# A change to a kernel

A Trainium2 kernel in Tile. Each change is traced through the code before it is run; then its result is given, and at the end why.

## The inputs

From the reference program:

~~~python
D_MODEL = 1024
BATCH = 1
SEQ = 2048
DEPTH = 1
N_META = 16
D_SSM = D_MODEL // 2
D_POOL = D_MODEL - D_SSM
SSM_GROUP = 16
SSM_GROUPS = D_SSM // SSM_GROUP
SSM_STATE = 64
POOL_WINDOWS = (2, 4, 8, 16)
POOL_GROUPS = len(POOL_WINDOWS)
POOL_GROUP_DIM = D_POOL // POOL_GROUPS
D_FF = ((8 * D_MODEL // 3 + 255) // 256) * 256
STEP_MIN = 1e-3
STEP_MAX = 1e-1
EPS = 1e-6
_first_inputs = first_inputs
_narrow_inputs = first_inputs
CHUNK = 64
D_MIX = D_MODEL
D_ATT = D_MIX // 2
N_ATT_HEADS = 8
ATT_HEAD_DIM = D_ATT // N_ATT_HEADS
LEFT_CHUNKS = 8
BAND = (LEFT_CHUNKS + 1) * CHUNK
REL_CLIP = 128
D_GLA_V = D_MIX - D_ATT
N_GLA_HEADS = 4
D_GLA_K = D_GLA_V // 2
GLA_HEAD_K = D_GLA_K // N_GLA_HEADS
GLA_HEAD_V = D_GLA_V // N_GLA_HEADS
GLA_LOW_RANK = 16
GLA_TAU = 16.0
D_PLE = 256
LN_EPS = 1e-5
RMS_EPS = 1e-6
DEEPNORM_ALPHA = (2.0 * DEPTH) ** 0.25
DEEPNORM_BETA = (8.0 * DEPTH) ** -0.25
D_IN_PROJ = 4 * D_ATT + 2 * D_GLA_K + 2 * D_GLA_V + GLA_LOW_RANK
def setup_inputs(seed=0):
    out = dict(first_inputs(seed))
    for name, value in second_inputs(seed + 1).items():
        if name != "x":
            out[name + "_2"] = value
    return out
def setup_inputs(seed=0):
    import zlib
    import numpy as np
    out = dict(_drawn_inputs(seed))
    spreads = {}
    factors = {}
    for name, (base, spread) in spreads.items():
        noise = np.random.default_rng([zlib.crc32(name.encode()), seed]).standard_normal(out[name].shape)
        drawn = base * np.exp(spread * noise) if base else spread * noise
        out[name] = __import__('jax').numpy.asarray(drawn.astype(out[name].dtype))
    for name, factor in factors.items():
        out[name] = (out[name] * factor).astype(out[name].dtype)
    return out
~~~

## The kernel

This version passes the check below. Parts that the changes do not touch are left out, as marked.

~~~python
from contextlib import ExitStack
import concourse.bass as bass
import concourse.tile as tile
from concourse import mybir
F32 = mybir.dt.float32
F32R = mybir.dt.float32r
I32 = mybir.dt.int32
AF = mybir.ActivationFunctionType
ALU = mybir.AluOpType
PSUM = bass.MemoryType.PSUM
D = 1024
KT = 8
S = 2048
# ... lines 14 to 17 left out
NB = 384
T = 8
NCH = L // T
NCR = S // T
# ... lines 22 to 24 left out
NFF = 22
# ... lines 26 to 30 left out
class Build:
# ... lines 32 to 35 left out
    def tt(self, o, x, y, op, eng=None):
        return (eng or self.dve).tensor_tensor(out=o, in0=x, in1=y, op=op)
    def ts(self, o, x, s1, op0, s2=None, op1=None, eng=None):
        kw = {} if op1 is None else {"op1": op1}
        (eng or self.dve).tensor_scalar(out=o, in0=x, scalar1=s1, scalar2=s2, op0=op0, **kw)
    def stt(self, o, x, s, y, op0, op1):
        return self.dve.scalar_tensor_tensor(out=o, in0=x, scalar=s, in1=y, op0=op0, op1=op1)
    def fn(self, o, x, func, **kw):
        return self.act.activation(out=o, in_=x, func=func, **kw)
    def load(self, o, i):
        self.nc.sync.dma_start(out=o, in_=i)
    def store(self, o, i):
        self.nc.scalar.dma_start(out=o, in_=i)
    def rstd(self, p, ps, n, scale, eps, name, bufs=1, keep=None):
        v = (keep or p).tile([128, n], F32, tag=name, name=name, bufs=bufs)
        self.ts(v, ps, scale, ALU.mult, eps, ALU.add)
        return self.rsqrt(p, v, n)
    def rsqrt(self, p, v, n):
# ... lines 54 to 57 left out
        self.stt(t, t, -0.5, v, ALU.mult, ALU.mult)
        self.stt(v, t, 1.5, y, ALU.add, ALU.mult)
        return v
    def load_raw(self, wp, src, shape, keep=None, eng=None):
        if keep is not None and keep is self.fin:
            raw = keep.tile(shape, F32, tag=f"wr{shape[1]}", name="wr", bufs=1)
        else:
            raw = wp.tile(shape, F32, tag="wr", name="wr", bufs=2)
        self.load(raw, src)
        return raw, wp, shape, keep, eng
    def split_w(self, raw, wp, shape, keep=None, eng=None):
        if shape[1] == 2 and not keep:
            t = self.w2.tile([128, 2, 2, 128], F32R, tag="w2", name="w2")
            hi, lo = t[:, 0], t[:, 1]
            self.fn(hi, raw, AF.Copy)
            self.tt(lo, raw, hi.bitcast(F32), ALU.subtract, eng=eng or self.pool)
            return hi, lo
        bufs, n = wp.bufs, ""
        if keep:
            bufs, n = 5, str(shape[1])
        with ExitStack() as ctx:
            if keep is not None and keep is self.fin:
                for i in self.last:
                    ctx.enter_context(self.tc.issue_after(i.ins))
            return self.split_in(raw, keep or wp, shape, bufs, n, eng)
    def split_in(self, raw, p, shape, bufs, n, eng):
        hi = p.tile(shape, F32R, tag="wh" + n, name="wh", bufs=bufs)
        self.fn(hi, raw, AF.Copy)
        lo = p.tile(shape, F32R, tag="wl" + n, name="wl", bufs=bufs)
        self.tt(lo, raw, hi.bitcast(F32), ALU.subtract, eng=eng or self.pool)
        return hi, lo
    def load_w(self, *d, **k):
        return self.split_w(*self.load_raw(*d, **k))
    def weights(self, stage):
        a, sh = self.a, [128, KT, 128]
        if stage == "out":
            for _ in range(3):
                for m in range(8):
# ... lines 96 to 106 stand in the diff
                        yield a[src][m], sh, None, None
                else:
                    for i in range(4):
                        yield a[src][i // 2, i % 2], [128, 4, n], None, None
        def gate(m, keep=None):
            yield a["w_ple_gate_2"][m], sh, keep, self.dve if m % 2 else None
            yield a["w_ple_2"][m], [128, 2, 128], keep, self.dve
        for b in range(4):
            for m in range(8):
                yield a["w_out_2"][m], sh, None, self.dve if m % 2 else None
                if b == 3 and m >= 3:
                    yield from gate(m, self.fin)
            for m in range(8 if b < 3 else 3):
                yield from gate(m)
    def get_w(self, ahead=1):
        def more():
            d = next(self.w_all, None)
            if d is not None:
                self.w_raw.append(self.load_raw(self.wp, *d))
            return bool(self.w_raw)
        while len(self.w_next) < 1 + ahead and (self.w_raw or more()):
            self.w_next.append(self.split_w(*self.w_raw.pop(0)))
        if not self.w_raw:
            more()
        return self.w_next.pop(0)
    def mm3(self, ps, hi, lo, xh, xl, first=True, last=True):
        n = len(hi)
        for k in range(n):
            self.pe.matmul(ps, lhsT=hi[k], rhs=xh[k], start=(first and k == 0), stop=False)
            self.pe.matmul(ps, lhsT=hi[k], rhs=xl[k], start=False, stop=False)
            self.pe.matmul(ps, lhsT=lo[k], rhs=xh[k], start=False, stop=(last and k == n - 1))
    def tree(self, p, sq, n, eng, tag):
        t4 = p.tile([128, 4, n], F32, tag=tag + "4", name="t4")
        eng.tensor_tensor(out=t4, in0=sq[:, 0:4], in1=sq[:, 4:8], op=ALU.add)
        eng.tensor_tensor(out=t4[:, 0:2], in0=t4[:, 0:2], in1=t4[:, 2:4], op=ALU.add)
        t1 = p.tile([128, n], F32, tag=tag + "1", name="t1")
        eng.tensor_tensor(out=t1, in0=t4[:, 0], in1=t4[:, 1], op=ALU.add)
        return t1
    def run(self):
        tc, a = self.tc, self.a
        with ExitStack() as ctx:
# ... lines 148 to 154 stand in the diff
                                    ("gg_d", [512, S], F32), ("gv_d", [S, 528], F32), ("mix_d", [D, S], F32)):
                setattr(self, name, dram.tile(shape, dt, name=name))
            const = self.const = ctx.enter_context(tc.tile_pool(name="const", bufs=1))
            self.vec = {}
            self.phase_mix()
            self.phase_main()
    def setup(self):
        const, a = self.const, self.a
        for names, n in ((("norm2_g", "final_norm_g", "ln_in_g_2", "ln_in_b_2", "ln_g_2", "ln_b_2", "b_ple_gate_2"), KT),
                         (("ssm_norm_g", "pool_norm_g", "gla_norm_g_2"), 4)):
# ... lines 165 to 167 left out
    def phase_mix(self):
        tc, a = self.tc, self.a
        g1 = self.vec["norm1_g"] = self.const.tile([128, KT], F32, name="v_norm1_g")
# ... lines 171 to 180 left out
        with ExitStack() as ctx:
            sp = self.sp = ctx.enter_context(tc.tile_pool(name="ssm", bufs=1))
            psx = self.psx = ctx.enter_context(tc.tile_pool(name="psx", bufs=2, space=PSUM))
            xp = ctx.enter_context(tc.tile_pool(name="xa", bufs=1, side="right"))
            wp = self.wpa = ctx.enter_context(tc.tile_pool(name="wpa", bufs=4, side="right"))
# ... lines 186 to 189 left out
            with tc.tile_pool(name="sst", bufs=1) as self.st_:
                ws = []
                for b in range(NBLK):
                    if b == 0:
                        ws = [self.load_w(wp, a["w_in"][0], [128, KT, 128])]
                    xh, xl = self.mix_load(b, xp)
                    self.mix_square(b, xp)
                    if b == 0:
                        ws += [self.load_w(wp, a["w_in"][m], [128, KT, 128], eng=self.dve) for m in range(1, 4)]
# ... lines 199 to 217 left out
            todo, n, prev = [], 0, None
            for b in range(NBLK):
                xh, xl = self.mix_load(b, xp)
# ... lines 221 to 275 left out
        self.same = self.sr.tile([128, T, 16], F32, name="same", bufs=1)
# ... lines 277 to 282 left out
        ps = self.psx.tile([128, NCR], F32, tag="y", name="yst")
        self.pe.matmul(ps, lhsT=self.same.rearrange("p a b -> p (a b)"), rhs=self.yacc, start=True, stop=True)
# ... lines 285 to 298 left out
    def mix_load(self, b, xp):
# ... lines 300 to 303 left out
        for q in range(4):
            raw = xp.tile([128, 2, NB], F32, tag="xraw", name="xraw", bufs=3)[:, :, 0:n]
            self.load(raw, xv[:, 2 * q:2 * q + 2, t0:t0 + n])
            hi = xp.tile([128, 2, NB], F32R, tag="xh", name="xh", bufs=6)
            lo = xp.tile([128, 2, NB], F32R, tag="xl", name="xl", bufs=6)
            for i in range(2):
                k = 2 * q + i
                h, l_ = hi[:, i, 0:n], lo[:, i, 0:n]
# ... lines 312 to 325 left out
        tiles = self.tiles_of(b)
# ... lines 327 to 331 left out
        ps = psa.tile([128, NB], F32, tag="acc", name="r1_ps")
# ... lines 333 to 338 left out
    def mix_u(self, b, m, w, xh, xl, xp, psa):
        hi, lo = w
        t0, n = BLOCKS[b]
        ps = psa.tile([128, NB], F32, tag="acc", name="acc")[:, 0:n]
# ... lines 343 to 351 left out
    def mix_v(self, i, c, ws, xh, xl, xp, psa):
        n = c.stop - c.start
        ps = psa.tile([128, 512], F32, tag="acc", name="acc")
        for k in range(KT):
            j = 4 * (k % 2)
            hi, lo = (w[:, j:j + 4].rearrange("p a b -> p (a b)") for w in ws[k // 2])
# ... lines 358 to 363 left out
    def mix_pool(self, i, vt, prev, xp, psa):
        ps = psa.tile([128, 4, 128], F32, tag="acc", name="band_ps")
# ... lines 366 to 380 left out
        sq = self.wpa.tile([128, KT, 128], F32, tag="wr", name="vsq", bufs=2)[:, 0:4]
# ... lines 382 to 392 left out
    def ssm_params(self):
        sp, a = self.sp, self.a
        tt, ts, stt = self.tt, self.ts, self.stt
        def pt(name, shape=None):
            return sp.tile(shape or [128, G], F32, name=name)
        def tmp(name, shape=None, bufs=1):
            return self.st_.tile(shape or [128, G], F32, tag="tmp_" + name, name="tmp_" + name, bufs=bufs)
# ... lines 400 to 510 left out
        for _ in range(3):
# ... lines 512 to 566 left out
    def sl(self, name, shape, bufs=2):
# ... lines 568 to 570 left out
        tt, pool, dve = self.tt, self.pool, self.dve
# ... lines 572 to 588 left out
        ps = psx.tile([128, GB, 128], F32, tag="y", name="m1t_ps")
# ... lines 590 to 593 left out
        ps = psx.tile([16, GB, 128], F32, tag="y", name="k_ps")
# ... lines 595 to 625 left out
    def ssm_run(self, bt):
        psx, tt, pool = self.psx, self.tt, self.pool
        def tl(name, shape, bufs=2):
# ... lines 629 to 635 left out
        for g in range(GB):
# ... lines 637 to 663 left out
            sq = self.yacc if gi == 0 else tl("th", [128, NCR])
# ... lines 665 to 670 left out
    def split(self, o_hi, o_lo, x, eng=None):
        self.fn(o_hi, x, AF.Copy)
        self.tt(o_lo, x, o_hi.bitcast(F32), ALU.subtract, eng=eng or self.pool)
    def add_sq(self, s, x, first, eng=None):
        if first:
            self.fn(s, x, AF.Square)
            return
        t = self.tmp("sq", 2)
        self.fn(t, x, AF.Square)
        self.tt(s, s, t, ALU.add, eng=eng or self.pool)
    def total(self, s, psp=None, tag="st", bufs=1):
        if psp is None and self.ffn:
            tag, bufs = "ps", 8
        ps = (psp or self.ps).tile([128, 512], F32, tag=tag, name="st", bufs=bufs)
        hi = self.tp.tile([128, 512], F32R, tag="sq", name="sq", bufs=2)
        self.tot_n += 1
        lo = self.tp.tile([128, 512], F32R, tag="rr" if self.fp is not None and self.tot_n % 2 else "rs_t", name="sl")
        self.fn(hi, s, AF.Copy)
        self.tt(lo, s, hi.bitcast(F32), ALU.subtract)
        self.pe.matmul(ps, lhsT=self.ones_r, rhs=hi, start=True, stop=False)
        self.pe.matmul(ps, lhsT=self.ones_r, rhs=lo, start=False, stop=True)
        return ps
    def phase_main(self):
        tc = self.tc
        self.tot_n, self.credit, self.rate, self.fill, self.todo, self.ev_n = 0, 0.0, 0.0, [], [], 0
        self.bg, self.ffn, self.slot_n, self.r2_todo = [], False, 0, []
        self.fp = self.fin = None
        with ExitStack() as ctx:
            x0 = ctx.enter_context(tc.tile_pool(name="xring0", bufs=16, side="right"))
            self.tp = ctx.enter_context(tc.tile_pool(name="tmp", bufs=1, side="right"))
            self.wp = ctx.enter_context(tc.tile_pool(name="wring", bufs=2, side="right"))
# ... lines 702 to 704 left out
            self.ts(self.g2s, self.vec["ssm_norm_g"], 0.5, ALU.mult)
            self.hb = self.tp.tile([128, KT], F32, name="hb")
            self.ts(self.hb, self.vec["b_ple_gate_2"], 0.5, ALU.mult)
            self.r2, self.acc = {}, {}
            self.w_all, self.w_raw, self.w_next = self.weights("out"), [], []
            with tc.tile_pool(name="ffn", bufs=1) as self.fp:
                self.xr.append(self.fp)
                with tc.tile_pool(name="psf", bufs=8, space=PSUM) as self.ps:
                    self.ffn = True
                    self.w_next.append(self.get_w(0))
                    self.xm = {b: [None] * KT for b in range(4)}
                    for part in (1, 0):
                        ins = [self.mix_in(b, part) for b in (0, 1)]
                        self.bg = ins
                        self.run_bg()
                        if part:
                            start = self.mix_start()
                    self.bg = [self.mix_in(b, part) for b in (2, 3) for part in (1, 0)]
                    self.mix_out((0, 1), start)
                    self.run_bg()
                    self.bg = [self.gu_in(0)]
                    self.mix_out((2,), steps=(4, 6))
# ... lines 727 to 733 stand in the diff
                            self.bg = [self.gu_in(1)]
                        else:
# ... lines 736 to 742 stand in the diff
                    self.ffn = False
                self.xr.pop()
            self.fp = None
            self.w2 = ctx.enter_context(tc.tile_pool(name="w2", bufs=1))
            self.ps_p = ctx.enter_context(tc.tile_pool(name="psp", bufs=2, space=PSUM))
            self.ps_v = ctx.enter_context(tc.tile_pool(name="psv", bufs=2, space=PSUM))
            with tc.tile_pool(name="att", bufs=1) as self.ap_, tc.tile_pool(name="gla", bufs=1) as self.gp, \
                    tc.tile_pool(name="pss", bufs=1, space=PSUM) as self.ps_s, \
                    tc.tile_pool(name="pst", bufs=2, space=PSUM) as self.ps_t:
# ... lines 752 to 757 left out
                self.stage, self.rate = 0, 2.0
                self.proj_half(0, 1, xs)
                xs = self.proj_in(1)
                self.stage, self.rate = 1, 3.0
                self.proj_half(1, 0, xs)
                self.stage = 2
                self.proj_half(1, 1, xs)
                self.stage, self.rate = 3, 2.4
# ... lines 766 to 770 left out
            with tc.tile_pool(name="fin", bufs=1) as self.fin, tc.tile_pool(name="psn", bufs=2, space=PSUM) as self.ps_n:
                self.out_block(3, xin)
    def x1(self, name, at=None):
        if self.ffn and at is None:
# ... lines 775 to 778 left out
        p = self.xr[self.x_n % 36 >= 16 if at is None else at]
        self.x_n += 1
        return p.tile([128, 512], F32R, tag="x", name=name)
    def xtile(self, at=None):
        return self.x1("xh", at), self.x1("xl", at)
    def tmp(self, tag, bufs=1, name=None):
        return self.tp.tile([128, 512], F32, tag=tag, name=name or tag, bufs=bufs)
    def bg_step(self, n=1):
        while n and self.bg:
            if next(self.bg[0], None) is None:
                self.bg.pop(0)
            else:
                n -= 1
    def run_bg(self):
        while self.bg:
            self.bg_step()
    def halves(self, x, f, eng=None):
        self.fn(x[0], f, AF.Copy)
        self.tt(x[1], f, x[0].bitcast(F32), ALU.subtract, eng=eng)
    def mix_in(self, b, part):
# ... lines 799 to 801 left out
        r = self.tmp("s", 2)
# ... lines 803 to 806 left out
        for k in range(4):
            x = self.xtile()
            raw, f = self.tmp("raw", 4), self.tmp("t", 2)
            if part:
                self.load(raw, self.yp_d[k * 128:(k + 1) * 128, t0:t0 + 512])
                self.stt(f, raw, self.vec["pool_norm_g"][:, k:k + 1], r, ALU.mult, ALU.mult)
            else:
                self.load(by_t(raw), self.ys_d[k, :, :, t0 // T:t0 // T + 64].rearrange("t p c -> p t c"))
                self.stt(by_c(f), raw.rearrange("p (t c) -> p c t", t=T), self.g2s[:, k:k + 1],
                         r.rearrange("p (t c) -> p c t", t=T), ALU.mult, ALU.mult)
            self.halves(x, f, self.pool if k % 2 else None)
# ... lines 818 to 820 left out
    def mix_mm(self, ps, w, b, part):
        ks = range(4 * part, 4 * part + 4)
        x = self.xm[b]
        self.mm3(ps, [w[0][:, k] for k in ks], [w[1][:, k] for k in ks], [x[k][0] for k in ks], [x[k][1] for k in ks],
                 first=part == 1, last=part == 0)
    def mix_ps(self):
        return self.ps.tile([128, 512], F32, tag="ps", name="mo", bufs=8)
    def mix_start(self):
        out = []
        for m in range(2):
            w = self.get_w(0 if m else 1)
            pss = [self.mix_ps() for _ in range(2)]
            for i in range(2):
                self.mix_mm(pss[i], w, i, 1)
            out.append((w, pss))
        return out
# ... lines 837 to 843 stand in the diff
                for part in (1, 0)[m < len(start):]:
                    self.mix_mm(pss[i], w, b, part)
                c = slice(b * 512, b * 512 + 512)
                xr, h = self.tmp("raw", 4), self.tmp("t", 2)
                self.load(xr, a["x"][m * 128:(m + 1) * 128, NMETA + c.start:NMETA + c.stop])
                self.tt(h, pss[i], xr, ALU.add)
                self.store(self.h1_d[m * 128:(m + 1) * 128, c], h)
                self.add_sq(ss[i], h, m == 0)
            if m == 2:
                for x in before:
                    self.mix_r2(*x)
            if (m or not start) and m in steps:
                self.bg_step()
        self.r2_todo = list(zip(bs, ss))
        if last:
            self.gu_prime()
            for _ in self.gw_steps:
                pass
    def mix_r2(self, b, ss):
        r = self.rstd(self.tp, self.total(ss), 512, 1.0 / D, EPS, "rr")
        self.store(self.r2_d[b:b + 1], r[0:1])
    def gu_in(self, half):
        r = []
        for i in range(2):
            t = self.fp.tile([128, 512], F32, tag="st2", name="r2", bufs=2)
            self.load(t, self.r2_d[2 * half + i:2 * half + i + 1].to_broadcast([128, 512]))
            r.append(t)
        self.xg = {p: [] for p in (1, 2, 6, 5, 7, 3, 4)}
        g = self.vec["norm2_g"]
        def fetch(k):
# ... lines 874 to 880 stand in the diff
        four = fetch(0)
        yield 1
        for k in range(4):
            for f, kk, i in four:
                self.stt(f, f, g[:, kk:kk + 1], r[i], ALU.mult, ALU.mult)
            b11, b12, b21, b22 = (f[0] for f in four)
            t1 = self.fp.tile([128, 512], F32, tag="ls", name="t1", bufs=3)
            self.tt(t1, b12, b11, ALU.subtract)
            self.tt(b12, b22, b12, ALU.subtract)
# ... lines 890 to 892 left out
            self.halves(x[1], b11)
            self.halves(x[2], b21)
            self.tt(b11, b22, t1, ALU.subtract)
            self.halves(x[6], b11, self.pool)
            self.halves(x[5], t1)
            self.halves(x[7], b12)
            self.halves(x[3], b22, self.pool)
            self.tt(b21, b21, b11, ALU.subtract)
            self.halves(x[4], b21)
            for p in x:
                self.xg[p].append(x[p])
            if k < 3:
                four = fetch(k + 1)
            yield 1
    def gu_load(self, j, up):
        if up:
            t = self.fp.tile([128, KT, 128], F32, tag="wru", name="wru", bufs=2)
        else:
            t = self.wp.tile([128, KT, 128], F32, tag="wr", name="wr", bufs=2)
        self.load(t, self.a["w_up" if up else "w_gate"][j])
# ... lines 913 to 918 stand in the diff
            w[p] = (h[:, lo4], l_[:, lo4])
            if q:
                w[q] = (h[:, hi4], l_[:, hi4])
        put(1, 2, *self.split_in(rg, self.wp, [128, KT, 128], 2, "", None))
# ... lines 923 to 930 stand in the diff
        self.tt(s2, ru[:, hi4], ru[:, lo4], ALU.subtract)
        th = self.fp.tile([128, 4, 128], F32R, tag="wth", name="wth", bufs=1)
        tl = self.fp.tile([128, 4, 128], F32R, tag="wtl", name="wtl", bufs=1)
        self.halves((th, tl), s2)
        put(6, None, th, tl)
        self.tt(rg[:, lo4], rg[:, lo4], s2, ALU.add)
        self.tt(rg[:, hi4], rg[:, hi4], s2, ALU.subtract)
        yield 1
        sh = self.fp.tile([128, KT, 128], F32R, tag="wsh", name="wsh", bufs=1)
        sl = self.fp.tile([128, KT, 128], F32R, tag="wsl", name="wsl", bufs=1)
        self.halves((sh, sl), rg)
        put(5, 3, sh, sl)
        yield 1
# ... lines 944 to 949 stand in the diff
    def gu_half(self, half):
        def product(ps, p, first, last):
            hi, lo = w[p]
            x = self.xg[p]
            ks = range(4)
            for k in ks:
                for n, (l_, r_) in enumerate(((hi, 0), (hi, 1), (lo, 0))):
                    self.pe.matmul(ps, lhsT=l_[:, k], rhs=x[k][r_], start=(first and k == n == 0),
                                   stop=(k == 3 and n == 2), skip_group_check=True)
        def bank(name):
            return self.ps.tile([128, 512], F32, tag="ps", name=name, bufs=8)
        def gated(g):
            th = self.tmp("raw", 4)
# ... lines 963 to 974 stand in the diff
            s1 = self.tmp("t", 2)
            self.fn(s1, pa, AF.Copy)
            product(pb, 2, True, True)
            self.tt(s1, pb, s1, ALU.add)
            h0 = gated(s1)
# ... lines 980 to 990 stand in the diff
            pc = bank("pc")
            product(pc, 5, True, False)
            p5 = self.tmp("raw", 4)
            self.fn(p5, pc, AF.Copy)
            next(nw, None)
            product(pa, 7, False, False)
            self.tt(p5, pa, p5, ALU.add)
            product(pc, 3, False, True)
# ... lines 999 to 1089 stand in the diff
    def proj_in_steps(self):
        self.ffn, self.x_n, self.xs1 = False, 20, []
        self.ffn = True
        for i in range(2):
            xs = []
            for k in range(KT):
                n = 20 + i * 16 + 2 * k
                xs += self.load_x(self.h2_d, slice(i * 512, i * 512 + 512), k + 1, k, int(n % 36 >= 16))
                yield 1
            self.xs1.append(xs)
    def norm(self, b):
        vec = self.vec
        gf = vec["final_norm_g"]
        c = slice(b * 512, b * 512 + 512)
        sq, sz, kept = self.stats[b % 2]
        def tiles(k):
            out = []
            for i in range(k, min(k + 2, KT)):
                if kept:
                    out.append((i, kept[i]))
                    continue
                t = self.fp.tile([128, 512], F32, tag="nh", name="nh", bufs=2)
# ... lines 1112 to 1118 stand in the diff
        r = self.rstd(self.tp, self.total(sq), 512, 1.0 / D, EPS, "ls", 3, self.fp)
        ts = tiles(0)
        yield 1
        sv = self.tmp("s", 2)
        for k in range(0, KT, 2):
            for i, z in ts:
                self.stt(z, z, gf[:, i:i + 1], mt, ALU.mult, ALU.subtract)
                self.add_sq(sv, z, i == 0)
                if not kept:
                    self.store(self.h3_d[i * 128:(i + 1) * 128, c], z)
            ts = tiles(k + 2)
            yield 1
        ts = tiles(0)
        yield 1
        pv = self.total(sv)
        sr = self.tmp("s", 2)
        self.tt(sr, r, r, ALU.mult)
        self.tt(sr, sr, pv, ALU.mult)
        s = self.rstd(self.tp, sr, 512, 1.0 / D, LN_EPS, "ls", 3, self.fp)
        self.tt(s, s, r, ALU.mult)
        yield 1
        for k in range(0, KT, 2):
            for i, z in ts:
                self.stt(z, z, vec["ln_in_g_2"][:, i:i + 1], s, ALU.mult, ALU.mult)
                self.fn(z, z, AF.Identity, bias=vec["ln_in_b_2"][:, i:i + 1])
                self.store(self.h2_d[i * 128:(i + 1) * 128, c], z)
            ts = tiles(k + 2)
            yield 1
    def step(self):
        for g in self.todo.pop(0) if self.todo else ():
            next(g, None)
    def pump(self, n=1.0):
        self.credit = min(self.credit + n * self.rate, 3.0)
        while self.credit >= 1 and self.fill and self.fill[0][0] <= self.stage:
            self.credit -= 1
            self.advance()
    def advance(self):
        if next(self.fill[0][1], None) is None:
            self.fill.pop(0)
    def drain(self, block):
        while self.fill and not {("a", block), ("g", block)} <= self.made:
            self.advance()
    def both(self, x, nx, y, ny):
        c = 0
        while nx or ny:
            c += ny
            if nx and next(x, None) is None:
# ... lines 1166 to 1168 left out
            while c >= nx and ny:
                c -= nx
                if next(y, None) is None:
# ... lines 1172 to 1174 left out
                if not nx:
                    c = 0
    def mmp(self, ps, w, x):
        hi, lo = w
        for k in range(0, KT, 4):
            ks = range(k, k + 4)
            self.mm3(ps, [hi[:, j] for j in ks], [lo[:, j] for j in ks], [x[j][0] for j in ks], [x[j][1] for j in ks],
                     first=k == 0, last=k == 4)
            self.pump(0.5)
# ... lines 1184 to 1190 stand in the diff
            self.tt(x[1], raw, x[0].bitcast(F32), ALU.subtract)
            xs.append(x)
        return xs
    def proj_in(self, half):
        return [self.load_x(self.h2_d, slice(half * 1024 + i * 512, half * 1024 + i * 512 + 512)) for i in range(2)]
    def bank(self, n, name):
        if self.ffn:
            return self.ps.tile([128, 512], F32, tag="ps", name=name, bufs=8)[:, 0:n]
        return self.ps_p.tile([128, n], F32, tag="p", name=name)
    def evac(self):
        self.ev_n += 1
        if self.fp is not None:
            return self.slot([128, 512], F32, "ev")
        return self.tmp("s", 2) if self.ev_n % 4 < 2 else self.tmp("t", 2)
    def proj_half(self, half, part, xs):
        a = self.a
        t0 = half * 1024
        def tokens(src, n, done):
            for cb in range(2):
                ws = [self.get_w(), self.get_w(0)]
                for t in range(8):
                    pt = self.bank(n, "pv")
                    x = xs[t // 4]
                    c = slice((t % 4) * 128, (t % 4) * 128 + 128)
                    for k in range(KT):
                        whi, wlo = ws[k // 4]
                        xh, xl = x[k][0][:, c], x[k][1][:, c]
                        self.pe.matmul(pt, lhsT=xh, rhs=whi[:, k % 4], start=(k == 0), stop=False)
                        self.pe.matmul(pt, lhsT=xh, rhs=wlo[:, k % 4], start=False, stop=False)
                        self.pe.matmul(pt, lhsT=xl, rhs=whi[:, k % 4], start=False, stop=(k == KT - 1))
                    self.pump(0.5)
                    done(cb, t0 + t * 128, pt)
                    if half == part == 0:
                        self.bg_step()
        def put_v(cb, t, pt):
            o = self.evac().bitcast(F32R).rearrange("p (j e x d) -> p j e x d", j=2, e=2, x=2)
            pv = pt.rearrange("p (j e d) -> p j e d", j=2, e=2)
            for e in range(2):
                self.fn(o[:, :, e, e], pv[:, :, e], AF.Copy)
            for e in range(2):
                self.tt(o[:, :, e, 1 - e], pv[:, :, e], o[:, :, e, e].bitcast(F32), ALU.subtract)
            self.store(self.vh_d[t:t + 128, cb * 512:(cb + 1) * 512], o.rearrange("p j e x d -> p (j e x d)").bitcast(F32))
# ... lines 1233 to 1241 left out
        for dst, tiles, scale in ((("q", 4, -0.125), ("k", 4, 1.0)),
# ... lines 1243 to 1245 left out
            for m in range(tiles):
                w = self.get_w()
                for i in range(2):
# ... lines 1249 to 1251 left out
                    if dst in "qk":
                        hi, lo = (self.evac().bitcast(F32R) for _ in range(2))
# ... lines 1254 to 1266 left out
    def bias_table(self):
        for h in range(8):
            e, f = (self.fp.tile([128, 512], F32, tag="nh", name="e", bufs=2) for _ in range(2))
            self.load(e[:, 0:257], self.a["rel_rev"][:, h])
            self.ts(e[:, 0:257], e[:, 0:257], -1.0, ALU.mult)
            self.dve.tensor_copy(out=f, in_=e[:, 0:1].to_broadcast([128, 512]))
            c = self.eb_d[:, h * 768:(h + 1) * 768]
            self.store(c[:, 0:512], f)
            self.store(c[:, 512:768], e[:, 1:257])
            yield 1
# ... lines 1277 to 1351 left out
    def att_turn(self, cur, ch):
# ... lines 1353 to 1361 left out
        hi, lo = self.PT[0][ch], self.PT[1][ch]
        self.fn(hi[:, o], tp[:, o], AF.Copy)
        self.tt(lo[:, o], tp[:, o], hi[:, o].bitcast(F32), ALU.subtract)
    def att_out(self, cur):
# ... lines 1366 to 1376 left out
        hi, lo = slice(e * 64, e * 64 + 64), slice(64 - e * 64, 128 - e * 64)
        tmp = self.tmp("sq", 2)[:, 0:256]
# ... lines 1379 to 1417 left out
    def gla_part(self, nbs):
        units = [(2 * nb + b, hp) for nb in nbs for b in range(2) for hp in range(2)]
        nxt = self.gla_gates(*units[0])
        yield 1
        for n, (b, hp) in enumerate(units):
            u = self.gla_inputs(*nxt)
            yield 1
            for pr in range(2):
                x = self.gla_inner(u, pr)
                yield 1
                if pr == 0 and n + 1 < len(units):
                    nxt = self.gla_gates(*units[n + 1])
# ... lines 1430 to 1439 left out
        tl, tt = self.gl_tile, self.tt
# ... lines 1441 to 1458 left out
        self.fn(az, z, AF.Abs, bias=b)
        self.ts(mn, z, b, ALU.add, 0.0, ALU.min)
        self.fn(az, az, AF.Exp, scale=-1.0)
        self.fn(az, az, AF.Ln, bias=self.ones[:, 0:1])
# ... lines 1463 to 1466 left out
        self.fn(eL, Lc, AF.Exp, scale=1.0 / 16)
        self.fn(en, Lc, AF.Exp, scale=-1.0 / 16)
# ... lines 1469 to 1471 left out
        self.fn(ed, ed, AF.Exp, scale=1.0 / 16)
# ... lines 1473 to 1476 left out
        tl, tt = self.gl_tile, self.tt
# ... lines 1478 to 1485 left out
        tt(kp, k, eL, ALU.mult, eng=self.pool)
        tt(ed, k, ed, ALU.mult, eng=self.pool)
# ... lines 1488 to 1496 left out
        at, kt = self.attm[pr % 2], self.ktp[pr % 2]
# ... lines 1498 to 1506 left out
    def gla_outer(self, u, pr, hp, x):
        kn, kp, kd, dec, gv, O = u
        at, kt = x
# ... lines 1510 to 1516 left out
        for h in range(2):
            self.pe.matmul(op[:, h], lhsT=gv[:, pr, h * 128:(h + 1) * 128], rhs=at[:, h], start=(h == 0), stop=False,
                           skip_group_check=True)
# ... lines 1520 to 1531 left out
    def gla_norm(self, u, nb, hp):
        O = u[5]
        c0 = slice(nb * 256, (nb + 1) * 256)
        sq = self.tmp("sq", 2)
        self.fn(sq, O.rearrange("p a b -> p (a b)"), AF.Square)
        ps = self.total(sq, self.ps_v, "v", 2)
# ... lines 1538 to 1542 left out
        self.fn(gt, gg, AF.Tanh, scale=0.5)
# ... lines 1544 to 1555 left out
    def out_block(self, b, xin, nxt=None):
# ... lines 1557 to 1560 left out
        rr, xin, kept = [], None, []
# ... lines 1562 to 1583 left out
        for m in range(KT):
# ... lines 1585 to 1589 left out
            if m == 5 and nxt is not None:
                self.drain(nxt)
                xin = self.out_in(nxt, 0)
        n = self.out_norm(b, res)
        self.todo = [[n], [n], [n]]
# ... lines 1595 to 1611 left out
        self.last = ia, self.stt(r, th, 0.5, r, ALU.mult, ALU.add)
    def last_gates(self, c, rr, pp, ws):
        N = 256
        norms = []
        tiles = [self.x1("res", 0).bitcast(F32) for _ in range(KT)]
        for m in range(3):
            self.out_gate(m, self.get_w(), self.get_w(), rr, pp, tiles[m], slice(0, 512))
        for part in range(2):
            cs = slice(part * N, part * N + N)
            res = [t[:, cs] for t in tiles]
            sz = self.fin.tile([128, N], F32, tag="sz", name="sz", bufs=1)
# ... lines 1623 to 1636 left out
        for _ in range(2):
            next(norms[1], None)
    def last_norm(self, cols, h, pm, N, last):
# ... lines 1640 to 1643 left out
        for k in range(KT):
            self.tt(h[k], h[k], mz, ALU.subtract, eng=self.pool if k % 3 == 2 else self.dve)
            sq = p.tile([128, N], F32, tag="sq", name="sq", bufs=3)
# ... lines 1647 to 1663 left out
    def out_norm(self, b, h):
        vec = self.vec
        sz = self.tmp("s", 2)
# ... lines 1667 to 1669 left out
        ps = self.total(sz, self.ps_v, "v", 2)
# ... lines 1671 to 1676 left out
        ps = self.total(sv, self.ps_v, "v", 2)
# ... lines 1678 to 1683 left out
def layouts(i):
# ... lines 1685 to 1692 left out
    def w(m):
        K,N=m.shape
# ... lines 1695 to 1740 left out
~~~

## The check

Each version is built for the chip and then run in the instruction-level simulator with its race detector on. The run must end, and the outputs must be finite and agree with the reference within bounds. A version can fail by a data race, a semaphore race, a deadlock, NaN or inf, wrong values, a read of memory that it has not written, or a refusal by the build. The simulator fills memory that was never written with NaN and refuses most reads of bytes that still belong to an earlier tile. Tile gives a tile its slot at its first write; tiles of one tag take their slots in the order in which the code first writes them, while other ready work may be reordered; a deadlock over slots is found when the kernel is built.

## Change 1, to the kernel above

~~~diff
--- before.py
+++ after.py
@@ -96,11 +96,6 @@
                     yield a["w_out"][m], sh, None, None if m % 2 else self.dve
             return
         for _ in range(2):
-            for j in range(NFF):
-                yield a["w_down"][j], sh, None, None
-        if stage == "down0":
-            return
-        for _ in range(2):
             for src, n in (("w_av", 256), ("w_in_2", 16), ("w_gv", 264), ("w_in_2", 20)):
                 if src == "w_in_2":
                     for m in range(n - 16 and 16, n):
@@ -148,7 +143,7 @@
             dram = ctx.enter_context(tc.tile_pool(name="dram", bufs=1, space=bass.MemoryType.DRAM))
             for name, shape, dt in (("u_d", [4, T, 128, NCH], F32), ("yp_d", [512, S], F32), ("ys_d", [4, T, 128, NCR], F32),
                                     ("h1_d", [D, S], F32), ("h2_d", [D, S], F32), ("r2_d", [4, 512], F32), ("ryp_d", [1, S], F32), ("rys_d", [T, NCR], F32),
-                                    ("h3_d", [D, S], F32), ("hid_d", [4, NFF, 128, 2, 512], F32),
+                                    ("h3_d", [D, S], F32), ("hd_d", [2, 7, NFF // 2, 128, 512], F32), ("sd_d", [4, NFF // 2, 128, 512], F32),
                                     ("eb_d", [128, 8 * 768], F32), ("qh_d", [512, S], F32), ("ql_d", [512, S], F32),
                                     ("kh_d", [512, S], F32), ("kl_d", [512, S], F32), ("vh_d", [S, 1024], F32),
                                     ("ag_d", [512, S], F32), ("gq_d", [256, S], F32), ("gk_d", [256, S], F32),
@@ -727,7 +722,7 @@
                     self.mix_out((3,), steps=(1, 4), last=True)
                     self.run_bg()
                     for half in range(2):
-                        self.bg = [self.norm(0), self.norm(1)] if half else [self.bias_table()]
+                        self.bg = [self.norm(1), self.norm(0)] if half else [self.bias_table()]
                         self.gu_half(half)
                         self.run_bg()
                         if half == 0:
@@ -736,7 +731,7 @@
                             self.bg = [self.proj_in_steps()]
                         self.down(half)
                         self.run_bg()
-                    self.bg = [self.norm(2), self.norm(3)]
+                    self.bg = [self.norm(3), self.norm(2)]
                     xs = self.xs1
                     self.proj_half(0, 0, xs)
                     self.run_bg()
@@ -837,7 +832,8 @@
     def mix_out(self, bs, start=(), steps=range(8), last=False):
         a = self.a
         before, self.r2_todo = self.r2_todo, []
-        ss = [self.fp.tile([128, 512], F32, tag="hid" if bs[0] else "st2", name="ss", bufs=2) for _ in bs]
+        ss = [self.fp.tile([128, 512], F32, tag="st2" if len(bs) > 1 else "hc" if bs[0] == 2 else "hd",
+                           name="ss", bufs=len(bs)) for _ in bs]
         for m in range(8):
             w, pss = start[m] if m < len(start) else (self.get_w(), [self.mix_ps() for _ in bs])
             for i, b in enumerate(bs):
@@ -874,7 +870,7 @@
             out = []
             for n, (kk, i) in enumerate(((k, 0), (k, 1), (k + 4, 0), (k + 4, 1))):
                 t0 = half * 1024 + i * 512
-                f = self.tmp("s", 2) if n % 2 else self.fp.tile([128, 512], F32, tag="nh", name="nh", bufs=2)
+                f = self.tmp("t" if half else "s", 2) if n % 2 else self.fp.tile([128, 512], F32, tag="nh", name="nh", bufs=2)
                 self.load(f, self.h1_d[kk * 128:(kk + 1) * 128, t0:t0 + 512])
                 out.append((f, kk, i))
             return out
@@ -913,6 +909,8 @@
         return t
     def gu_w(self, j):
         rg, ru = self.gu_raws
+        nxt = self.gu_js[j + 1:j + 2]
+        j = self.gu_js[j]
         w = self.gw = {}
         lo4, hi4 = slice(0, 4), slice(4, 8)
         def put(p, q, h, l_):
@@ -923,8 +921,8 @@
         yield 1
         if ru is None:
             ru = self.gu_load(j, True)
-        if j + 1 < NFF:
-            self.gu_raws = [self.gu_load(j + 1, up) for up in (False, True)]
+        if nxt:
+            self.gu_raws = [self.gu_load(nxt[0], up) for up in (False, True)]
         self.tt(ru[:, lo4], rg[:, lo4], ru[:, lo4], ALU.subtract, eng=self.pool)
         yield 1
         s2 = self.tmp("sq", 2).rearrange("p (a b) -> p a b", a=4)
@@ -944,6 +942,7 @@
         put(7, 4, *self.split_in(ru, self.wp, [128, KT, 128], 2, "", None))
         yield 1
     def gu_prime(self):
+        self.gu_js = [i // 2 + i % 2 * (NFF // 2) for i in range(NFF)]
         self.gu_raws = [self.gu_load(0, False), None]
         self.gw_steps = self.gu_w(0)
         next(self.gw_steps)
@@ -963,12 +962,17 @@
             self.fn(th, g, AF.Tanh, scale=0.5)
             self.stt(th, th, 1.0, g, ALU.add, ALU.mult)
             return th
-        def put(i, h):
-            x = self.fp.tile([128, 2, 512], F32R, tag="hid", name="hid", bufs=2)
-            self.split(x[:, 0], x[:, 1], h)
-            self.store(self.hid_d[2 * half + i, j], x.bitcast(F32))
+        def keep(name):
+            return self.fp.tile([128, 512], F32, tag=name, name=name, bufs=1)
+        def less(o, x, y):
+            self.tt(o, x, y, ALU.subtract, eng=self.pool)
+        def put(p, x):
+            self.store(self.hd_d[half, p - 1, jj], x)
+        sums = iter(()) if half else self.down_sums()
         for j in range(NFF):
+            jj, late = j // 2, j % 2
             w = self.gw
+            next(sums, None)
             nw = self.gu_w(j + 1) if j + 1 < NFF else iter(())
             pa, pb = bank("pa"), bank("pb")
             product(pa, 1, True, False)
@@ -980,11 +984,10 @@
             next(nw, None)
             next(nw, None)
             if j == NFF - 1:
-                self.w_all = self.weights(f"down{half}")
-                self.w_next.append(self.get_w(0))
                 self.down_start(half)
-                self.fetch()
-                self.fetch()
+                self.dn_load()
+                self.dn_load()
+                self.dn_split()
             product(pa, 6, False, False)
             s2 = self.tmp("t", 2)
             self.fn(s2, pa, AF.Copy)
@@ -999,91 +1002,169 @@
             self.tt(s2, pc, s2, ALU.add)
             h1 = gated(s2)
             next(nw, None)
-            if j == NFF - 1:
-                self.fetch()
-                self.fetch()
-            self.tt(h1, h1, p5, ALU.mult)
-            put(1, h1)
+            if late:
+                self.tt(h1, h1, p5, ALU.mult)
+                put(3, h1)
+                less(hb, h1, hb)
+                put(7, hb)
+                less(hc, h1, hc)
+                put(6, hc)
+            else:
+                hb = keep("hb")
+                self.tt(hb, h1, p5, ALU.mult)
+            next(sums, None)
             if j == 0 and self.r2_todo:
                 self.mix_r2(*self.r2_todo.pop())
             if j % 2:
                 self.bg_step()
             product(pa, 4, False, True)
-            self.tt(h0, pa, h0, ALU.mult)
-            put(0, h0)
+            if late:
+                self.tt(h0, pa, h0, ALU.mult)
+                put(2, h0)
+                less(ha, h0, hc)
+                put(4, ha)
+            else:
+                ha, hc = keep("ha"), keep("hc")
+                self.tt(ha, pa, h0, ALU.mult)
+                put(1, ha)
+                less(hc, hb, ha)
+                put(5, hc)
             next(nw, None)
             self.bg_step()
     def slot(self, shape, dt, name):
-        tag, bufs = (("wru", 2), ("wru", 2), ("wsh", 1), ("wsl", 1), ("hid", 2), ("hid", 2))[self.slot_n % 6]
+        tag, bufs = (("wru", 2), ("wru", 2), ("wsh", 1), ("wsl", 1), ("hc", 1), ("hd", 1))[self.slot_n % 6]
         self.slot_n += 1
         return self.fp.tile(shape, dt, tag=tag, name=name, bufs=bufs)
+    SUMS = {5: 0, 7: 1, 3: 2, 6: 3}
+    def down_sums(self):
+        wd, h = self.a["w_down"], NFF // 2
+        def fetch(j, m):
+            t = self.fp.tile([128, 4, 128], F32, tag="ls", name="sd", bufs=3)
+            self.load(t[:, 0:2], wd[j][:, m::4])
+            self.load(t[:, 2:4], wd[j + h][:, m::4])
+            return t
+        todo = [(j, m) for j in range(h) for m in range(4)]
+        nxt = fetch(*todo[0])
+        for i, (j, m) in enumerate(todo):
+            t = nxt
+            if i + 1 < len(todo):
+                nxt = fetch(*todo[i + 1])
+            for o, x, y, op in ((1, 0, 1, ALU.subtract), (3, 3, 1, ALU.subtract), (0, 0, 3, ALU.add), (2, 2, 3, ALU.subtract)):
+                self.tt(t[:, o], t[:, x], t[:, y], op, eng=self.pool)
+            self.store(self.sd_d[:, j, :, m * 128:(m + 1) * 128].rearrange("s p c -> p s c"), t)
+            yield 1
     def down_start(self, half):
-        self.order = []
-        for b in (2 * half, 2 * half + 1):
-            self.order += [(b, j, None) for j in range(NFF)]
-            if b == 1:
-                self.order.append(None)
-            self.order += [(b, None, q) for q in range(4)]
-        self.got = []
-    def fetch(self):
-        if self.order and self.order[0] is None:
-            self.order.pop(0)
-            self.slot_n += 2
-        if self.order:
-            b, j, q = self.order.pop(0)
-            if q is None:
-                x = self.slot([128, 2, 512], F32R, "hin")
-                self.load(x.bitcast(F32), self.hid_d[b, j])
-            else:
-                x = self.slot([128, 2, 512], F32, "h1")
-                self.load(x, self.pair(self.h1_d, b, q))
-            self.got.append(x)
-    def pair(self, d, b, q):
-        return d[q * 256:(q + 1) * 256, b * 512:(b + 1) * 512].rearrange("(k p) t -> p k t", p=128)
+        self.dn_half, self.dn_l, self.dn_s, self.dn_raw, self.dn_ops = half, 0, 0, [], []
+        self.dn = [(p, j) for p in (1, 2, 6, 5, 7, 3, 4) for j in range(NFF // 2)]
+    def dn_load(self):
+        n = self.dn_l
+        if n == len(self.dn):
+            return
+        self.dn_l += 1
+        p, j = self.dn[n]
+        if n % 2 == 0:
+            self.dn_w = self.wp.tile([128, 2, 512], F32, tag="wr", name="wr", bufs=2)
+        w = self.dn_w[:, n % 2]
+        if p in self.SUMS:
+            self.load(w, self.sd_d[self.SUMS[p], j])
+        else:
+            c = 4 * (p == 4)
+            self.load(w, self.a["w_down"][j + (p != 1) * (NFF // 2)][:, c:c + 4].rearrange("p a b -> p (a b)"))
+        x = self.tmp("s", 2) if n < 2 else self.tmp("raw", 4)
+        self.load(x, self.hd_d[self.dn_half, p - 1, j])
+        self.dn_raw.append((w, x))
+    def dn_split(self):
+        if not self.dn_raw or self.dn_s == len(self.dn):
+            return
+        w, x = self.dn_raw.pop(0)
+        if self.dn_s % 3 == 1:
+            wh, wl, xh, xl = (self.fp.tile([128, 512], F32R, tag=t, name=t, bufs=1) for t in ("wth", "wtl", "hc", "hd"))
+        else:
+            h, l_ = (self.wp.tile([128, 2, 512], F32R, tag=t, name=t, bufs=2) for t in ("wh", "wl"))
+            wh, xh, wl, xl = h[:, 0], h[:, 1], l_[:, 0], l_[:, 1]
+        self.halves((wh, wl), w)
+        self.halves((xh, xl), x)
+        self.dn_s += 1
+        self.dn_ops.append((wh, wl, xh, xl))
     def down(self, half):
         gf = self.vec["final_norm_g"]
-        self.fetch()
-        self.stats = []
-        for i in range(2):
+        for _ in range(3):
+            self.dn_load()
+        self.dn_split()
+        pb, pa = ([self.ps.tile([128, 512], F32, tag="ps", name=n, bufs=8) for _ in range(4)] for n in ("pb", "pa"))
+        outs = [(i, m) for i, m0 in ((0, 0), (1, 4), (1, 0), (0, 4)) for m in range(m0, m0 + 4)]
+        h1, kept, sums, hold, post = [], [[None] * KT for _ in range(2)], {}, {}, []
+        def fetch():
+            if outs:
+                i, m = outs.pop(0)
+                if half:
+                    t = kept[i][m] = self.fp.tile([128, 512], F32, tag="x", name="h3", bufs=20)
+                else:
+                    t = self.fp.tile([128, 512], F32, tag=("ha", "hb")[m % 2], name="h3", bufs=1)
+                b = 2 * half + i
+                self.load(t, self.h1_d[m * 128:(m + 1) * 128, b * 512:(b + 1) * 512])
+                h1.append((t, i, m))
+        def out(x):
+            o, i, m = h1.pop(0)
             b = 2 * half + i
-            pss = []
-            for j in range(NFF):
-                x = self.got.pop(0)
-                hi, lo = self.get_w()
-                for m in range(KT):
-                    if j == 0:
-                        pss.append(self.ps.tile([128, 512], F32, tag="ps", name="dn", bufs=8))
-                    self.mm3(pss[m], [hi[:, m]], [lo[:, m]], [x[:, 0]], [x[:, 1]], first=j == 0, last=j == NFF - 1)
-                self.fetch()
-                if (j % 4 == 1 and not i) if half == 0 else i:
-                    self.bg_step()
-            if i and half == 0:
-                self.gu_prime()
-                next(self.gw_steps)
-                next(self.gw_steps)
-            kept = []
-            if i:
-                sq, sz = (self.fp.tile([128, 512], F32, tag="st2", name="st2", bufs=2) for _ in range(2))
+            self.stt(o, x, 0.5, o, ALU.mult, ALU.add)
+            first = i not in sums
+            if first:
+                sums[i] = [self.tmp("s", 2) if i else self.fp.tile([128, 512], F32, tag="st2", name="st2", bufs=2)
+                           for _ in range(2)]
+            sq, sz = sums[i]
+            self.add_sq(sq, o, first)
+            if first:
+                self.ts(sz, o, gf[:, m:m + 1], ALU.mult)
             else:
-                sq, sz = self.tmp("s", 2), self.tmp("s", 2)
-            for q in range(4):
-                x = self.got.pop(0)
-                for e in range(2):
-                    m = 2 * q + e
-                    o = x[:, e]
-                    if half:
-                        o = self.fp.tile([128, 512], F32, tag="x", name="h3", bufs=20)
-                        kept.append(o)
-                    self.stt(o, pss[m], 0.5, x[:, e], ALU.mult, ALU.add)
-                    self.add_sq(sq, o, m == 0)
-                    if m:
-                        self.stt(sz, o, gf[:, m:m + 1], sz, ALU.mult, ALU.add)
-                    else:
-                        self.ts(sz, o, gf[:, 0:1], ALU.mult)
-                if not half:
-                    self.store(self.pair(self.h3_d, b, q), x)
-                self.fetch()
-            self.stats.append((sq, sz, kept))
+                self.stt(sz, o, gf[:, m:m + 1], sz, ALU.mult, ALU.add)
+            if not half:
+                self.store(self.h3_d[m * 128:(m + 1) * 128, b * 512:(b + 1) * 512], o)
+            fetch()
+        def places(p):
+            two = [self.fp.tile([128, 2, 512], F32, tag=t, name="hold", bufs=n)
+                   for t, n in ((("wsh", 1), ("wsl", 1)) if p == 5 else (("wru", 2), ("wru", 2)))]
+            hold[p] = [t[:, e] for t in two for e in range(2)]
+        def done(p, m):
+            ps = (pa if p in (1, 6, 7, 4) else pb)[m]
+            if p in (1, 6, 5):
+                if m == 0:
+                    places(p)
+                self.fn(hold[p][m], ps, AF.Copy)
+            elif p == 4:
+                out(ps)
+            else:
+                x = hold[{2: 1, 7: 5, 3: 6}[p]][m]
+                self.tt(x, ps, x, ALU.add)
+                out(x)
+        for _ in range(2):
+            fetch()
+        for n, (p, j) in enumerate(self.dn):
+            self.dn_split()
+            self.dn_load()
+            wh, wl, xh, xl = self.dn_ops.pop(0)
+            ps = pa if p in (1, 6, 7, 4) else pb
+            for m in range(4):
+                c = slice(m * 128, m * 128 + 128)
+                for i, (l_, r_) in enumerate(((wh, xh), (wh, xl), (wl, xh))):
+                    self.pe.matmul(ps[m], lhsT=l_[:, c], rhs=r_, start=(p in (1, 2, 5) and j == i == 0),
+                                   stop=(j == NFF // 2 - 1 and i == 2), skip_group_check=True)
+            if post:
+                done(*post.pop(0))
+            if j == NFF // 2 - 1:
+                post += [(p, m) for m in range(4)]
+            if n % 4 == 1:
+                self.bg_step()
+            if n == 75:
+                if half:
+                    self.w_all = self.weights("proj")
+                    self.w_next.append(self.get_w(0))
+                else:
+                    self.gu_prime()
+                    next(self.gw_steps)
+        while post:
+            done(*post.pop(0))
+        self.stats = [(*sums[i], kept[i] if half else []) for i in range(2)]
         if half == 0:
             for _ in self.gw_steps:
                 pass
@@ -1112,7 +1193,7 @@
                 self.load(t, self.h3_d[i * 128:(i + 1) * 128, c])
                 out.append((i, t))
             return out
-        for _ in range(3 if b % 2 == 0 else 0):
+        if b % 2:
             yield 1
         mt = self.fp.tile([128, 512], F32, tag="ls", name="mt", bufs=3)
         self.ts(mt, self.total(sz), 1.0 / D, ALU.mult)
@@ -1184,7 +1265,7 @@
     def load_x(self, src, cols, n=KT, k0=0, at=None):
         xs = []
         for k in range(k0, n):
-            raw = self.tmp("raw", 4)
+            raw = self.fp.tile([128, 512], F32, tag="nh", name="nh", bufs=2) if self.ffn else self.tmp("raw", 4)
             self.load(raw, src[k * 128:(k + 1) * 128, cols])
             x = self.xtile(at)
             self.fn(x[0], raw, AF.Copy)
~~~

### Trace

1. Hunks in order.
 - `weights`: the `w_down` stream goes.
 - DRAM: `hid_d` becomes `hd_d [2,7,11,128,512]` and `sd_d [4,11,128,512]`.
 - `norm` order becomes 1,0 and 3,2.
 - `mix_out`: `ss` moves to tags `st2`/`hc`/`hd`.
 - `gu_in(1)` takes `t` instead of `s`.
 - `gu_w`/`gu_prime`: order through `gu_js`.
 - `gu_half`: `ha`/`hb`/`hc`, seven stored products' operands, `down_sums` in tag `ls`.
 - `slot`: `hc`/`hd` for `hid`.
 - `down`: 77 streamed steps, eight banks `pa`/`pb`, holds in `wru`/`wsh`/`wsl`, outputs in `ha`/`hb` or `x`.
 - `norm`: one delay for odd b. `load_x`: `nh` while `ffn`.

2. Index order. `gu_js` is 0, 11, 1, 12, …, 10, 21. `gu_w` takes `nxt` from position j+1 before rebinding j; at position 21 `nxt` is empty. Even trips give hidden tile jj, odd ones jj+11, so `ha`,`hb`,`hc` set on an even trip feed the following odd one. The pairing holds.

3. Right operands. Even: put 1 = B11, `hb` = B12, put 5 = B12−B11 = T1. Odd: `h1` = B22 to 3, `hb` = B22−B12 to 7, `hc` = B22−T1 = T2 to 6, `h0` = B21 to 2, `ha` = B21−T2 to 4. In-place `less` runs on GpSimd over SBUF, which is legal. All seven planes are written for jj 0..10.

4. Left operands. `t` holds A11, A21, A12, A22 (`m::4` picks m and m+4). The four ops give t1 = A11−A21, t3 = A22−t1, t0 = A11+t3 = A21+A22, t2 = A12−t3. `SUMS` maps 5, 7, 3, 6 to planes 0, 1, 2, 3: right. Are all 44 units made? `next(sums, None)` stands twice per trip, 22 trips, 44 nexts, and the store precedes each yield. `sd_d` is complete before the first plane-3 load (step 22 of `down`).

5. Recombination. `pa` accumulates P1, P6, P7, P4; `pb` takes P2, restarts at P5, adds P3. Outputs: hold1+P2 = C11; hold5+(P1+P6+P7) = C22; hold6+(P5+P3) = C12; `pa` at the end is U3 plus A22(B21−T2) = C21. `outs` order (0,0),(1,4),(1,0),(0,4) agrees with p = 2, 7, 3, 4. Direct weights: p 1 tile j, p 2 and 4 tile j+11, columns 0 or 4. The 0.5 offsets the `(tanh+1)*g` form. Values are right.

6. PSUM. Does a phase overwrite a bank before it is evacuated? Phases occupy steps 0-10, 11-21, 22-32, 33-43, 44-54, 55-65, 66-76, alternating banks except 1→2→6→5→7→3→4, which is pa,pb,pa,pb,pa,pb,pa. `done` runs in the next phase's first four steps: P2 leaves at 22-25, P5 restarts `pb` at 33; P6 is copied at 33-36, P7 begins at 44. Each bank has its own full tile, so `first_mm` clearing the whole 2 KiB bank, as the Trainium skill's PSUM page states, harms no other group. Accumulating on after a synchronised read is allowed by the same page. All eight `ps` slots are held: does background work want one? `gu_in` and `proj_in_steps` call no `total`. Closed.

7. `wr` slots. Loads 0,1 fill tile 0, 2,3 tile 1; load 4 begins tile 2 and needs tile 0 released, yet split 1 is written after it. Could that lock? Split 1 uses `wth`,`wtl`,`hc`,`hd` and data already loaded as n=1; nothing in it depends on load 4, and it runs on other queues. It proceeds and frees tile 0. In the loop, step n splits n+2 and loads n+5: load 6 at step 1 follows split 3, load 8 at step 3 follows split 5. Last, load 76 is at step 71, split 76 at step 74.

8. Split slots. Three ops are live (n, n+1, n+2); exactly one has index%3==1, in the single-buffer tags, and two sit in `wh`/`wl`. Op n+2's reuse is of op n−1, already multiplied. In `gu_half` the first split takes the slot of products 1 and 2, both issued earlier. At n=75, op 76 (76%3=1) is in `wth`/`hc`, op 74 is finished, so `gu_prime` or `get_w` gets a `wh`. `wth` for the next gate weights is written only after the loop, after op 76.

9. hold1 in `wru` ends at step 25, hold6 begins at 33 and ends at 69, before `gw_steps` loads `wru` at 75. No overlap.

10. `st2`. `gu_in(1)` keeps r in both `st2` slots while `down(0)` needs two for `sums[0]`. Background steps come at n = 1, 5, 9, 13, 17, 21: the fetch and k = 0..3, k = 2 taking two. The last use of r is at 21; `sums[0]` first writes at 22. That is ordered, with no background step to spare.

11. `s`. `sums[1]` takes both slots at step 55 and keeps them until `norm(1)` or `norm(3)`. Who else writes `s` between? `gu_in(1)` now uses `t`; `evac` uses `slot` while `fp` lives; the `s` operands of ops 0 and 1 are earlier. `norm(b odd)` runs first and reads sz and sq through `total` before writing `sv`, so its own request is served. The next `dn_load` in `s` comes after both norms: 12+11 yields against 31 background steps.

12. `ls`, `nh`, `x`, `raw`. `down_sums` is used in half 0 alone and finishes there; norm's three `ls` tiles fit. `proj_in_steps` takes `nh` after both norms read their last; its 16 steps fit in 19. `x` tag: 16 kept tiles against `bufs=20`; the ring pools named by `xr` are partly unprinted, but the kept count is the old one. `raw` carries at most four of four in the loop. `ha`/`hb` alternate, each next load after the store.

13. `mix_out`. The pair's `ss` in `st2` is read at m==2 of block 2, before `gu_in(0)` starts at m=4. Block 2's `hc` is read at m==2 of block 3, before `keep("hc")`; block 3's `hd` at j==0. Fine.

14. Space: `hid` was 2×4 KiB; `ha`,`hb`,`hc`,`hd` are 4×2 KiB. Equal. After the removed fetches, `w_all` for `proj` is set at 75 with `w_next` empty, since 24 `w_out` tiles were consumed.

15. No fault followed through. The riskiest new access is `sums[0]` in `st2` while `gu_in(1)` holds r, closed by `if n % 4 == 1:` with six yields before step 22. Remaining doubt lies in unprinted lines and the stepped slice `m::4`. The forecast is a pass.

Verdict before the run: it passes the check (chance of passing: 80 in 100).

### Result

The version passed the check. It also gave the right result on a Trainium2 chip.

## Why change 1 passed

A near version deadlocked:

~~~text
DeadlockException: Deadlock detected!
Tile h3_14899 (needed by I-14900, InstDMACopy from kernel.py::46) is waiting for a slot of tag 'x' of pool 'ffn' (bufs=20); all of that tag's slots are held by xh_10091, xh_10093, xh_10095, xh_10097, xh_10099, xh_10101, xh_10103, xh_10224, xh_10226, xh_10228, xl_10092, xl_10094, xl_10096, xl_10098, xl_10100, xl_10102, xl_10104, xl_10225, xl_10227, xl_10229.
Tile s_11920 (needed by I-11922, InstActivation from kernel.py::44) is waiting for a slot of tag 's' (without tag= or offset=, a tile's tag is its name) of pool 'tmp' (bufs=2); all of that tag's slots are held by s_10277, s_10278.
[cut]
~~~

From that version to this one:

~~~diff
--- before.py
+++ after.py
@@ -1111,5 +1111,5 @@
             first = i not in sums
             if first:
-                sums[i] = [self.tmp("s", 2) if i == 0 else self.fp.tile([128, 512], F32, tag="st2", name="st2", bufs=2)
+                sums[i] = [self.tmp("s", 2) if i else self.fp.tile([128, 512], F32, tag="st2", name="st2", bufs=2)
                            for _ in range(2)]
             sq, sz = sums[i]
~~~

The place most easily broken is tag `s` of pool `tmp`, two slots. `down` keeps `sq` and `sz` per block until `norm` reads them, and `norm` itself takes `s` for `sv` and `sr`. The background order is `[self.norm(1), self.norm(0)]`. This version puts `sums[1]` in `s` and `sums[0]` in `st2` with `self.tmp("s", 2) if i else self.fp.tile(...)`. `norm(1)` reads `sz` and `sq` through `self.total(...)` before `add_sq(sv, z, i == 0)` first writes `sv`, so the slots it needs come free by its own earlier reads.

The near version differs only in `if i == 0`: block 0's sums sat in `s`. Then `norm(1)` needs a slot for `sv`, while both are held until `norm(0)`, which the code writes later. The message fits: `s_11920`, needed by an `InstActivation`, waits on `s_10277` and `s_10278`; likely these are `sv` (its first write is a Square) and `sums[0]`. The wait of `h3_14899` for tag `x` is likely a follow-on, with the holders likely `gu_in(1)` operands; the message is cut there.

The rule, from the checker's terms and the message: a tile cannot get its slot while the holders' last reads depend on it, or on work that waits behind it.

The trace in hindsight. Step 11 decided it: "`norm(b odd)` runs first and reads sz and sq through `total` before writing `sv`" frees `s` here because those sums are the ones in `s`; in the near version the order was the same but `s` held block 0's sums. Step 15 instead ranked `st2` as the riskiest access. Step 4 is false at "first plane-3 load (step 22 of `down`)": operand 22 is loaded five steps ahead, at step 17; `down_sums` still ends earlier, in `gu_half(0)`. Step 6 is false at "alternating banks except": the seven phases alternate `pa`, `pb` with no exception. The pass settles the doubt about `m::4` and the unprinted lines for this run; step 12's ring pools rested on those lines. The separate chip run also gave the right result.

To carry over. When a change stores per-block sums in a tag that the consumer also takes for scratch, check that the block consumed first is the one whose sums hold that tag, and that its reads precede the scratch tile's first write.
